# A change to a kernel

A Trainium2 kernel in Tile. Each change is traced through the code before it is run; then its result is given, and at the end why.

## The reference

~~~python
import math
import jax, jax.numpy as jnp
from jax import lax
import numpy as np
D_MODEL = 1024
BATCH = 1
SEQ = 1024
DEPTH = 2
N_META = 16
CHUNK = 64
N_PAD = (-N_META) % CHUNK
DN_HEADS = 4
DN_HEAD_DIM = 128
DN_WIDTH = DN_HEADS * DN_HEAD_DIM
SC_GROUPS = 4
SC_WIDTH = D_MODEL - DN_WIDTH
MIX_WIDTH = DN_WIDTH + SC_WIDTH
DN_CONV = 3
SC_CONV = 3
D_FF = ((-(-8 * D_MODEL // 3) + 255) // 256) * 256
RMS_EPS = 1e-6
L2_EPS = 1e-6
IN_SIZES = (3 * DN_WIDTH, DN_WIDTH, 2 * DN_HEADS, 2 * DN_HEADS, SC_WIDTH, SC_WIDTH, SC_WIDTH)
IN_WIDTH = 4 * DN_WIDTH + 4 * DN_HEADS + 3 * SC_WIDTH
kernel_name = "hymba_gdn_shortconv_encoder"
def rmsnorm(x, w):
    xf = x.astype(jnp.float32)
    y = xf * lax.rsqrt(jnp.mean(xf * xf, axis=-1, keepdims=True) + RMS_EPS)
    return (y * w.astype(jnp.float32)).astype(x.dtype)
def l2norm(x):
    xf = x.astype(jnp.float32)
    return xf * lax.rsqrt(jnp.sum(xf * xf, axis=-1, keepdims=True) + L2_EPS)
def depthwise_conv_centred(x, w):
    K, C = w.shape
    return lax.conv_general_dilated(
        x, w.astype(x.dtype)[:, None, :], window_strides=(1,),
        padding=[(K // 2, K // 2)], dimension_numbers=('NWC', 'WIO', 'NWC'),
        feature_group_count=C)
def chunk_gated_delta_rule(q, k, v, g, beta):
    Bsz, T, H, Dk = q.shape
    Dv = v.shape[-1]
    N = T // CHUNK
    def to_chunks(t):
        return jnp.swapaxes(t.reshape((Bsz, N, CHUNK) + t.shape[2:]), 2, 3)
    q = to_chunks(q) * (Dk ** -0.5)
    k = to_chunks(k)
    v = to_chunks(v)
    g = to_chunks(g)
    beta = to_chunks(beta)
    G = jnp.cumsum(g, axis=-1)
    incl = jnp.tril(jnp.ones((CHUNK, CHUNK), dtype=bool))
    strict = jnp.tril(jnp.ones((CHUNK, CHUNK), dtype=bool), -1)
    decay_mat = jnp.exp(jnp.where(incl, G[..., :, None] - G[..., None, :], -jnp.inf))
    kb = k * beta[..., None]
    vb = v * beta[..., None]
    M = jnp.where(strict, jnp.einsum('bnhid,bnhjd->bnhij', kb, k) * decay_mat, 0.0)
    A = M + jnp.eye(CHUNK, dtype=M.dtype)
    u = lax.linalg.triangular_solve(A, vb, left_side=True, lower=True, unit_diagonal=True)
    w = lax.linalg.triangular_solve(A, kb * jnp.exp(G)[..., None], left_side=True, lower=True,
                                    unit_diagonal=True)
    attn = jnp.einsum('bnhid,bnhjd->bnhij', q, k) * decay_mat
    q_dec = q * jnp.exp(G)[..., None]
    k_dec = k * jnp.exp(G[..., -1:] - G)[..., None]
    g_last = jnp.exp(G[..., -1])
    def step(S, inp):
        u_c, w_c, qd_c, kd_c, a_c, gl_c = inp
        v_new = u_c - jnp.einsum('bhcd,bhde->bhce', w_c, S)
        o = jnp.einsum('bhcd,bhde->bhce', qd_c, S) + jnp.einsum('bhij,bhje->bhie', a_c, v_new)
        S = S * gl_c[..., None, None] + jnp.einsum('bhcd,bhce->bhde', kd_c, v_new)
        return S, o
    S0 = jnp.zeros((Bsz, H, Dk, Dv), jnp.float32)
    xs = tuple(jnp.moveaxis(t, 1, 0) for t in (u, w, q_dec, k_dec, attn, g_last))
    _, o = lax.scan(step, S0, xs)
    o = jnp.transpose(o, (1, 0, 3, 2, 4))
    return o.reshape(Bsz, T, H, Dv)
def hybrid_mixer(h, w_in, conv_qkv_w, a_log, dt_bias, dn_norm_w, sc_conv_w, w_out):
    Bsz, L, _ = h.shape
    proj = h @ w_in.astype(h.dtype)
    idx = list(np.cumsum(IN_SIZES)[:-1])
    qkv, z, b_raw, a_raw, sc_b, sc_c, sc_h = jnp.split(proj, idx, axis=-1)
    qkv = jax.nn.silu(depthwise_conv_centred(qkv, conv_qkv_w))
    q, k, v = jnp.split(qkv, 3, axis=-1)
    q = l2norm(q.reshape(Bsz, L, DN_HEADS, DN_HEAD_DIM))
    k = l2norm(k.reshape(Bsz, L, DN_HEADS, DN_HEAD_DIM))
    v = v.reshape(Bsz, L, DN_HEADS, DN_HEAD_DIM).astype(jnp.float32)
    beta = jax.nn.sigmoid(b_raw.astype(jnp.float32)).reshape(Bsz, L, 2, DN_HEADS)
    g = -jnp.exp(a_log.astype(jnp.float32)) * jax.nn.softplus(
        a_raw.astype(jnp.float32).reshape(Bsz, L, 2, DN_HEADS) + dt_bias.astype(jnp.float32))
    def lpad(t):
        return jnp.pad(t, ((0, 0), (N_PAD, 0)) + ((0, 0),) * (t.ndim - 2))
    def flip(t):
        return jnp.flip(t, axis=1)
    qp, kp, vp, gp, bp = lpad(q), lpad(k), lpad(v), lpad(g), lpad(beta)
    o_fwd = chunk_gated_delta_rule(qp, kp, vp, gp[:, :, 0], bp[:, :, 0])
    o_bwd = flip(chunk_gated_delta_rule(flip(qp), flip(kp), flip(vp),
                                        flip(gp[:, :, 1]), flip(bp[:, :, 1])))
    o = (o_fwd + o_bwd)[:, N_PAD:]
    o = o * lax.rsqrt(jnp.mean(o * o, axis=-1, keepdims=True) + RMS_EPS)
    zf = z.astype(jnp.float32).reshape(Bsz, L, DN_HEADS, DN_HEAD_DIM)
    o = (o * dn_norm_w.astype(jnp.float32) * jax.nn.silu(zf)).reshape(Bsz, L, DN_WIDTH)
    o = o.astype(h.dtype)
    y_sc = sc_b * depthwise_conv_centred(sc_c * sc_h, sc_conv_w)
    mix = jnp.concatenate([o, y_sc], axis=-1)
    return mix @ w_out.astype(h.dtype)
def swiglu(h, w_gate_up, w_down):
    gate, up = jnp.split(h @ w_gate_up.astype(h.dtype), 2, axis=-1)
    return (jax.nn.silu(gate) * up) @ w_down.astype(h.dtype)
def setup_inputs(seed: int = 0) -> dict:
    key = jax.random.key(seed)
    ks = jax.random.split(key, 16)
    f32 = jnp.float32
    x = jax.random.normal(ks[0], (BATCH, SEQ, D_MODEL), f32)
    meta_tokens = jax.random.normal(ks[1], (N_META, D_MODEL), f32)
    norm1_w = 1.0 + 0.01 * jax.random.normal(ks[2], (DEPTH, D_MODEL), f32)
    w_in = jax.random.normal(ks[3], (DEPTH, D_MODEL, IN_WIDTH), f32) * D_MODEL ** -0.5
    conv_qkv_w = jax.random.normal(ks[4], (DEPTH, DN_CONV, 3 * DN_WIDTH), f32) * DN_CONV ** -0.5
    a_log = jnp.log(jax.random.uniform(ks[5], (DEPTH, 2, DN_HEADS), f32, minval=1.0, maxval=16.0))
    dt = jnp.exp(jax.random.uniform(ks[6], (DEPTH, 2, DN_HEADS), f32,
                                    minval=math.log(1e-3), maxval=math.log(1e-1)))
    dt_bias = dt + jnp.log(-jnp.expm1(-dt))
    dn_norm_w = 1.0 + 0.01 * jax.random.normal(ks[7], (DEPTH, DN_HEAD_DIM), f32)
    sc_conv_w = jax.random.normal(ks[8], (DEPTH, SC_CONV, SC_WIDTH), f32) * SC_CONV ** -0.5
    w_out = jax.random.normal(ks[9], (DEPTH, MIX_WIDTH, D_MODEL), f32) * MIX_WIDTH ** -0.5
    norm2_w = 1.0 + 0.01 * jax.random.normal(ks[10], (DEPTH, D_MODEL), f32)
    w_gate_up = jax.random.normal(ks[11], (DEPTH, D_MODEL, 2 * D_FF), f32) * D_MODEL ** -0.5
    w_down = jax.random.normal(ks[12], (DEPTH, D_FF, D_MODEL), f32) * D_FF ** -0.5
    final_norm_w = 1.0 + 0.01 * jax.random.normal(ks[13], (D_MODEL,), f32)
    return {"x": x, "meta_tokens": meta_tokens, "norm1_w": norm1_w, "w_in": w_in,
            "conv_qkv_w": conv_qkv_w, "a_log": a_log, "dt_bias": dt_bias,
            "dn_norm_w": dn_norm_w, "sc_conv_w": sc_conv_w, "w_out": w_out,
            "norm2_w": norm2_w, "w_gate_up": w_gate_up, "w_down": w_down,
            "final_norm_w": final_norm_w}
def reference(x, meta_tokens, norm1_w, w_in, conv_qkv_w, a_log, dt_bias, dn_norm_w,
              sc_conv_w, w_out, norm2_w, w_gate_up, w_down, final_norm_w):
    Bsz = x.shape[0]
    meta = jnp.broadcast_to(meta_tokens.astype(x.dtype)[None], (Bsz, N_META, D_MODEL))
    h = jnp.concatenate([meta, x], axis=1)
    for l in range(DEPTH):
        h = h + hybrid_mixer(rmsnorm(h, norm1_w[l]), w_in[l], conv_qkv_w[l], a_log[l],
                             dt_bias[l], dn_norm_w[l], sc_conv_w[l], w_out[l])
        h = h + swiglu(rmsnorm(h, norm2_w[l]), w_gate_up[l], w_down[l])
    h = rmsnorm(h, final_norm_w)
    return h[:, N_META:]
_drawn_inputs = setup_inputs
def setup_inputs(seed=0):
    import zlib
    import numpy as np
    out = dict(_drawn_inputs(seed))
    spreads = {}
    factors = {'meta_tokens': 2.865,
     'norm1_w': 3.116,
     'dn_norm_w': 8.0,
     'norm2_w': 6.153,
     'final_norm_w': 5.486}
    for name, (base, spread) in spreads.items():
        noise = np.random.default_rng([zlib.crc32(name.encode()), seed]).standard_normal(out[name].shape)
        drawn = base * np.exp(spread * noise) if base else spread * noise
        out[name] = __import__('jax').numpy.asarray(drawn.astype(out[name].dtype))
    for name, factor in factors.items():
        out[name] = (out[name] * factor).astype(out[name].dtype)
    return out
~~~

## The kernel

This version passes the check below. Parts that the changes do not touch are left out, as marked.

~~~python
from contextlib import ExitStack
import concourse.bass as bass
import concourse.tile as tile
from concourse import mybir
from concourse._compat import with_exitstack
F32 = mybir.dt.float32
F32R = mybir.dt.float32r
BF16 = mybir.dt.bfloat16
AF = mybir.ActivationFunctionType
ALU = mybir.AluOpType
DEPTH = 2
D = 1024
KT = 8
NMETA = 16
L = 1040
H = 4
HD = 128
FT = 22
# ... lines 19 to 26 left out
FULL = [(0, 348), (348, 694), (694, 1040)]
TAIL = [(16, 528), (528, 1040)]
LATE = [(14, 356), (356, 698), (698, 1040)]
NP = FT // 2
BLOCKS = (3, 3, 3, 2)
@with_exitstack
def trunk(ctx: ExitStack, tc: tile.TileContext, xT, w_in, w_ba, w_out, w_gu, w_dn,
          par_d, alog_d, dtb_d, cst_d, eye_d, out):
    nc = tc.nc
    sb = ctx.enter_context(tc.tile_pool(name="sb", bufs=1))
    wp = ctx.enter_context(tc.tile_pool(name="wp", bufs=3))
    dram = ctx.enter_context(tc.tile_pool(name="dram", bufs=1, space=bass.MemoryType.DRAM))
    psp = ctx.enter_context(tc.tile_pool(name="psp", bufs=2, space=bass.MemoryType.PSUM))
    cnt = [0]
    def nm(p):
        cnt[0] += 1
        return f"{p}_{cnt[0]}"
    def big(tag, dt=F32):
        return sb.tile([128, 4, L], dt, tag=tag, name=nm(tag))
    def row(tag, dt=F32, bufs=1):
        return sb.tile([128, L], dt, tag=tag, bufs=bufs, name=nm(tag))
    def t2k(tag):
        return sb.tile([128, 4, 128], F32, tag="ck2", bufs=5, name=nm(tag))
    def c4k(tag="c"):
        return sb.tile([128, L], F32, tag="c", bufs=2, name=nm(tag))
    def bank(tag):
        return psp.tile([128, 512], F32, tag=tag, bufs={"acc": 3, "a": 1, "f": 2, "b": 2}[tag], name=nm("p" + tag))
    def pa():
        return bank("a")
    turn = [0]
    def pacc():
        return bank("acc")
    def pwide():
        turn[0] += 1
        return bank(("acc", "f", "acc", "f", "acc")[turn[0] % 5])
    def pfirst():
        turn[0] += 1
        return bank(("f", "f", "acc")[turn[0] % 3])
    dep = mybir.DependencyInfo(mybir.DependencyClass.Sync, mybir.DependencyReason.DATA)
    def after(ins, prev):
        if prev is not None:
            tc.add_manual_dep(ins.ins, prev.ins.name, dep, reason="order")
        return ins
    def at_prio(p):
        tc.cur_priority = p
    mm = nc.tensor.matmul
    act = nc.scalar.activation
    tt = nc.vector.tensor_tensor
    stt = nc.vector.scalar_tensor_tensor
    ts = nc.vector.tensor_scalar
    ptt = nc.gpsimd.tensor_tensor
    dma = nc.sync.dma_start
    adma = nc.scalar.dma_start
    qdma = nc.gpsimd.dma_start
    par = sb.tile([128, P_W], F32, name="par")
    dma(par, par_d)
    ones = sb.tile([128, 128], F32, name="ones")
    nc.vector.memset(ones, 1.0)
    epsc = sb.tile([128, 1], F32, name="epsc")
    act(out=epsc, in_=ones[:, 0:1], func=AF.Copy, scale=EPS)
    spin = bank("a")
# ... lines 88 to 94 stand in the diff
        if raw is None:
            raw = wp.tile([128, WK, 128], F32, tag="raw", bufs=2, name=nm("raw"))
        dma(raw[:, 0:kk, :], src)
        lastw[0] = act(out=hi, in_=raw[:, 0:kk, :], func=AF.Copy)
        lastw[1] = tt(out=lo, in0=raw[:, 0:kk, :], in1=hi.bitcast(F32), op=ALU.subtract)
    def wload(src, nk):
        res = []
        step = min(nk, WK)
        for k0 in range(0, nk, step):
            kk = min(step, nk - k0)
            hi = wp.tile([128, WK, 128], F32R, tag="whi", name=nm("whi"))
            lo = wp.tile([128, WK, 128], F32R, tag="wlo", name=nm("wlo"))
            wsplit(src[:, k0:k0 + kk, :], hi[:, 0:kk, :], lo[:, 0:kk, :])
            for k in range(kk):
                res.append((hi[:, k, :], lo[:, k, :]))
        return res
    def dense_by_halves(ws, xs, chunks, evac, tags):
        banks = [bank(t) for t in tags]
        K = len(xs)
        for a in range(0, K, K // 2):
            for ps, (n0, n1) in zip(banks, chunks):
                for k in range(a, a + K // 2):
                    (wh, wl), (xh, xl) = ws[k], xs[k]
                    mm(ps[:, :n1 - n0], wh, xh[:, n0:n1], start=(k == 0), stop=False)
                    mm(ps[:, :n1 - n0], wh, xl[:, n0:n1], start=False, stop=False)
# ... lines 120 to 126 stand in the diff
    def dense(ws, xs, chunks, evac, pool=None):
        for (n0, n1) in chunks:
            n = n1 - n0
            ps = (pool or pacc)()
            K = len(xs)
            here = tc.cur_priority
            if mmp[0] is not None:
                at_prio(mmp[0])
            for k in range(K):
                (wh, wl), (xh, xl) = ws[k], xs[k]
                mm(ps[:, :n], wh, xh[:, n0:n1], start=(k == 0), stop=False)
                mm(ps[:, :n], wh, xl[:, n0:n1], start=False, stop=False)
                mm(ps[:, :n], wl, xh[:, n0:n1], start=False, stop=(k == K - 1))
            if mmp[0] is not None:
                mmp[0] = tc.cur_priority
                at_prio(here)
            here = tc.cur_priority
            if evp[0] is not None:
                at_prio(evp[0])
            evac(ps[:, :n], n0, n1)
# ... lines 147 to 153 stand in the diff
    def split_scaled(h, wcol, xh, xl):
        act(out=xh, in_=h, func=AF.Copy, scale=wcol)
        return stt(out=xl, in0=h, scalar=wcol, in1=xh.bitcast(F32), op0=ALU.mult, op1=ALU.subtract)
    def add_sq(h, ss, first, add=nc.vector.tensor_tensor, dve=False, prev=None):
        if first:
            after(act(out=ss, in_=h, func=AF.Square), prev)
        else:
            sq = c4k("sq")[:, 0:h.shape[1]]
            if dve:
                after(tt(out=sq, in0=h, in1=h, op=ALU.mult), prev)
            else:
                after(act(out=sq, in_=h, func=AF.Square), prev)
            add(out=ss, in0=ss, in1=sq, op=ALU.add)
    cols = {}
    spread = [None]
    def final_scale(parts):
        nt = sum(t.shape[1] for t in parts[0]) // 128
        ps = bank("a")
        for j in range(nt):
            for i, ts_ in enumerate(parts):
                t = ts_[j // 2][:, 128 * (j % 2):128 * (j % 2) + 128]
                mm(ps[:, j:j + 1], t, ones[:, 0:1], start=(i == 0), stop=(i == len(parts) - 1))
        r = sb.tile([128, 4], F32, tag="st", bufs=2, name=nm("rt"))[:, 0:nt]
        act(out=r, in_=ps[:, 0:nt], func=AF.Sqrt, scale=1.0 / D, bias=cols["eps"])
        nc.vector.reciprocal(out=r, in_=r)
        dg = t2k("dg")[:, 0:nt, :]
        spread[0] = tt(out=dg, in0=ident.unsqueeze(1).to_broadcast([128, nt, 128]), in1=r.unsqueeze(2).to_broadcast([128, nt, 128]), op=ALU.mult)
        bc = bank("b")
        for j in range(nt):
            mm(bc[:, 128 * j:128 * j + 128], ones, dg[:, j, :], start=True, stop=True)
        return bc[:, 0:128 * nt]
    def finish_bc(ss, n0, n1, dst, ps=None):
        e = (n1 - n0) // 4
        sums = ps is None
        ps = bank("a") if sums else ps
        for j in range(4 if sums else 0):
            mm(ps[32 * j:32 * j + 32, 0:e], ones[:, 0:32], ss[:, n0 + e * j:n0 + e * j + e], start=True, stop=True, skip_group_check=True)
        r = c4k("r")[:, 0:e]
        act(out=r, in_=ps[:, 0:e], func=AF.Sqrt, scale=1.0 / D, bias=cols["eps"])
        nc.vector.reciprocal(out=r, in_=r)
        dma(dst[:, 0:e], r.rearrange("(a b) c -> a b c", b=32)[:, 0, :])
        if 4 * e == L:
            dma(ss[:, n0:n1], dst.rearrange("a e -> (a e)").partition_broadcast(128))
        else:
            dma(ss[:, n0:n1].rearrange("p (a e) -> p a e", a=4), dst[:, 0:e].partition_broadcast(128))
    S = [(("a0", "a1", "a2"), "a3"), (("b0", "b1", "b2"), "b3")]
    def new_x(tags):
        (t0, t1, t2), r = tags
        A, B, C = big(t0, F32R), big(t1, F32R), big(t2, F32R)
        R = [row(r, F32R, 3) for _ in range(3)] + [row(r + "f", F32R)]
        return [(A[:, k, :], B[:, k, :]) for k in range(4)] + [(C[:, k, :], R[k]) for k in range(4)]
    x = new_x(S[0])
    h0 = [big(S[1][0][0]), big(S[1][0][1])]
    ss = row("rstd")
    hv = [h0[m // 4][:, m % 4, :] for m in range(KT)]
    lasts = []
    pre = {}
    for m in range(KT):
        cs = FULL if m == 0 else [(0, L)]
        for (n0, n1) in cs:
            dma(hv[m][:, n0:n1], xT[m][:, n0:n1])
# ... lines 215 to 231 left out
    jobs.extend([None, lambda: first_sums(0), lambda: first_sums(4)])
# ... lines 233 to 252 left out
    for l in range(DEPTH):
# ... lines 254 to 275 left out
        def conv(src, dst, wc, prev=None, a=0):
            b = a + 2 if a else 0
            after(act(out=dst[:, b:L], in_=src[:, b:L], func=AF.Copy, scale=pcol(wc + 1)), prev)
# ... lines 279 to 320 left out
                tt(out=sv[0][:, 36 * d:36 * d + 36].rearrange("p (c h) -> p c h", c=9), in0=psv[:, :, 1, 4 * d:4 * d + 4],
                   in1=dtb[:, l, 4 * d:4 * d + 4].unsqueeze(1).to_broadcast([128, 9, 4]), op=ALU.add)
                ts(out=sv[0][:, 72 + 36 * d:108 + 36 * d].rearrange("p (c h) -> p c h", c=9), in0=psv[:, :, 0, 4 * d:4 * d + 4], scalar1=-1.0, scalar2=None, op0=ALU.mult)
            act(out=sv[1], in_=sv[0], func=AF.Abs)
            act(out=sv[1], in_=sv[1], func=AF.Exp, scale=-1.0)
            ts(out=sv[2], in0=sv[1], scalar1=2.0, scalar2=None, op0=ALU.add)
            nc.vector.reciprocal(out=sv[2], in_=sv[2])
            tt(out=sv[1], in0=sv[1], in1=sv[2], op=ALU.mult)
            tt(out=sv[2], in0=sv[1], in1=sv[1], op=ALU.mult)
            ts(out=sv[3], in0=sv[2], scalar1=1.0 / 17.0, scalar2=None, op0=ALU.mult)
            for q in (15, 13, 11, 9, 7, 5, 3):
                stt(out=sv[3], in0=sv[3], scalar=1.0 / q, in1=sv[2], op0=ALU.add, op1=ALU.mult)
            stt(out=sv[3], in0=sv[3], scalar=1.0, in1=sv[1], op0=ALU.add, op1=ALU.mult)
            ts(out=sv[0], in0=sv[0], scalar1=0.0, scalar2=None, op0=ALU.max)
            stt(out=sv[0], in0=sv[3], scalar=2.0, in1=sv[0], op0=ALU.mult, op1=ALU.add)
            nA = scr[:, 600:608]
            act(out=nA, in_=alog[:, l, :], func=AF.Exp)
            ts(out=nA, in0=nA, scalar1=-1.0, scalar2=None, op0=ALU.mult)
            for d in range(2):
                tt(out=g[:, d], in0=sv[0][:, 36 * d:36 * d + 36].rearrange("p (c h) -> p c h", c=9),
                   in1=nA[:, 4 * d:4 * d + 4].unsqueeze(1).to_broadcast([128, 9, 4]), op=ALU.mult)
                ts(out=g[:, d, 0, :], in0=g[:, d, 0, :], scalar1=mask16, scalar2=None, op0=ALU.mult)
            psG = bank("b")
            for d in range(2):
                mm(psG[:, 36 * d:36 * d + 36], (utri, ltri)[d], fl(g)[:, 36 * d:36 * d + 36], start=True, stop=True)
            mm(psG[:, 72:144], ones, fl(g), start=True, stop=True)
            ts(out=fl(negG), in0=psG[:, 0:72], scalar1=-1.0, scalar2=None, op0=ALU.mult)
            psT = bank("b")
            nc.tensor.transpose(psT[0:72, 0:128], fl(negG), ident)
            grows = gt[0:72, 2, 0:128]
            nc.vector.tensor_copy(grows, psT[0:72, 0:128])
            dma(gd, grows)
            tt(out=fl(nGb), in0=fl(negG), in1=sv[0][:, 72:144], op=ALU.subtract)
            act(out=fl(negE), in_=psG[:, 0:72], func=AF.Exp)
            ts(out=fl(negE), in0=fl(negE), scalar1=-1.0, scalar2=None, op0=ALU.mult)
            tt(out=fl(bkd), in0=psG[:, 72:144], in1=fl(nGb), op=ALU.add)
            act(out=fl(bkd), in_=fl(bkd), func=AF.Exp)
            act(out=fl(gl), in_=psG[:, 72:144], func=AF.Exp)
            return g, negG, nGb, negE, gl, bkd
        kq = {"q": big(Y[0][1]), "k": big(Y[0][0])}
        QT, KTt = kq["q"], kq["k"]
        if last:
            nc.gpsimd.memset(QT[:, :, 0:16], 0.0)
        def normalise(dst, l2, r):
            r4 = row(Y[1] + "f")[:, 0:260]
            act(out=r4, in_=l2[:, 0:260], func=AF.Sqrt, scale=1.0, bias=epsc)
            nc.vector.reciprocal(out=r4, in_=r4)
            for h in range(H):
                qdma(rnd[r + h].rearrange("(a c) -> a c", a=4), r4.rearrange("(a b) c -> a b c", b=32)[:, h, :])
            for h in range(H):
                bc = c4k("bc")
                qdma(bc, rnd[r + h].partition_broadcast(128))
                tt(out=dst[:, h, :], in0=dst[:, h, :], in1=bc, op=ALU.mult)
        B = [slice(32 * b, 32 * b + 32) for b in range(4)]
        def to_tokens(src, half, col, q, prev=None):
            s0 = 16 + 512 * half
            kt = t2k("kt").rearrange("p a b -> p (a b)")
            after(nc.vector.transpose(out=kt, in_=src[:, s0:s0 + 512]), prev)
            for a in range(4):
                q(vkd[1 + 4 * half:5 + 4 * half, :, col[0], col[1] + 32 * a:col[1] + 32 * a + 32].rearrange("c (b i) j -> i (c b) j", i=32),
                  kt[B[a]].rearrange("i (t j) -> i t j", j=32))
# ... lines 382 to 392 stand in the diff
        dtd = dram.tile([9, 2, 128, 512], F32, name=nm("dtd"))
        Pd, Pv = [], []
        Z0 = P0
        def span(c):
            return (16, 0) if c == 0 else (128, 16 + 128 * (c - 1))
        ptm = []
        def chunk_p(c):
            if not Pd:
                Pd.extend(sb.tile([128, 4 * L], F32, tag=f"P{d}", name=nm("P")) for d in range(2))
                Pv.extend(p[:, 0:4096].rearrange("p (q i) -> p q i", i=128) for p in Pd)
                p_ = sb.tile([128, 4 * L], F32, tag=Y[0][2], name=nm("ptm"))
                ptm.extend(p_[:, 512 * i:512 * i + 512].rearrange("p (h i) -> p h i", h=4) for i in range(8))
            n, s0 = span(c)
            kk = bank("b").rearrange("p (h i) -> p h i", h=4)
            for h in range(H):
                mm(kk[0:n, h, 0:n], KTt[:, h, s0:s0 + n], KTt[:, h, s0:s0 + n], start=True, stop=True)
            for d in (dirs0 if c == 0 else (0, 1)):
                gr = ptm[(2 * c + d) % 8]
                qdma(gr[0:n, :, 0:n], gd[36 * d + 4 * c:36 * d + 4 * c + 4, 0:n].partition_broadcast(n))
                tt(out=gr[0:n, :, 0:n], in0=gr[0:n, :, 0:n], in1=off[0:n, d, 0:n].unsqueeze(1).to_broadcast([n, 4, n]), op=ALU.add)
                for h in range(H):
                    act(out=gr[0:n, h, 0:n], in_=gr[0:n, h, 0:n], func=AF.Exp, scale=-1.0, bias=nGb[0:n, d, c, h:h + 1])
                adma(dtd[c, d].rearrange("p (h i) -> p h i", h=4)[0:n, :, 0:n], gr[0:n, :, 0:n])
                dst = P0[d] if c == 0 else Pv[d][:, 4 * c - 4:4 * c, :]
                tt(out=dst, in0=kk[0:n, :, 0:n], in1=gr[0:n, :, 0:n], op=ALU.mult)
            if c == 8:
                mrow = row(Y[1] + "f")
                for d in dirs0:
                    meta(d, mrow[32 * d:32 * d + 4, 0:768].rearrange("p (w a b) -> p w a b", w=3, a=16))
        def meta(d, mt):
            Wm, Zm, Tm = (mt[:, i] for i in range(3))
            qdma(m0d[d, 0].rearrange("h j i -> j h i"), P0[d])
            qdma(Wm, m0d[d, 0])
            qdma(Zm, eye_d[0:4, :, :][:, 0:16, 0:16])
            for s in (range(15, 0, -1) if d == 0 else range(0, 15)):
                r0, r1, a0, a1 = (0, s, s, 16) if d == 0 else (s + 1, 16, 0, s + 1)
                sh = [4, r1 - r0, a1 - a0]
                ptt(out=Tm[:, r0:r1, a0:a1], in0=Wm[:, r0:r1, s:s + 1].to_broadcast(sh), in1=Zm[:, s:s + 1, a0:a1].to_broadcast(sh), op=ALU.mult)
                ptt(out=Zm[:, r0:r1, a0:a1], in0=Zm[:, r0:r1, a0:a1], in1=Tm[:, r0:r1, a0:a1], op=ALU.subtract)
            qdma(m0d[d, 1], Zm)
            qdma(P0[d], m0d[d, 1].rearrange("h j i -> j h i"))
        def chunk_a(c):
            n, s0 = span(c)
            qk = bank("b").rearrange("p (h i) -> p h i", h=4)
            low(lambda: [mm(qk[0:n, h, 0:n], KTt[:, h, s0:s0 + n], QT[:, h, s0:s0 + n], start=True, stop=True) for h in range(H)])
            if c > 0:
                raw = t2k("qk")
                act(out=raw, in_=qk, func=AF.Copy)
                dma(qkd[c], raw.rearrange("p a b -> p (a b)"))
                return
            for d in dirs0:
                dt_ = t2k("dt")
                adma(dt_[0:n, :, 0:n], dtd[c, d].rearrange("p (h i) -> p h i", h=4)[0:n, :, 0:n])
                tt(out=at0[d], in0=qk[0:n, :, 0:n], in1=dt_[0:n, :, 0:n], op=ALU.mult)
        tmp0 = []
        subs = {}
        Tm = None
        def sub_start():
            nonlocal Tm
            tmp0.append(big(Y[0][2]))
            Tm = sb.tile([128, 2, 128], F32, tag="off", name=nm("Tm")).rearrange("p a b -> p (a b)")
            v = [tmp0[0][:, i, 0:1024] for i in range(4)]
            for d in range(2):
# ... lines 456 to 461 left out
                subs[d] = W, Xi
        def substitute(d):
            W, Xi = subs[d]
            prev = subs.get("end")
            for j in (range(0, 31) if d == 0 else range(31, 0, -1)):
# ... lines 467 to 469 left out
                after(tt(out=t, in0=W[:, i0:i1, j:j + 1].to_broadcast(sh), in1=Xi[:, j:j + 1, a0:a1].to_broadcast(sh), op=ALU.mult), prev)
                prev = None
                subs["end"] = tt(out=Xi[:, i0:i1, a0:a1], in0=Xi[:, i0:i1, a0:a1], in1=t, op=ALU.subtract)
        def invert(d):
            P_ = Pv[d]
            W, Xi = subs[d]
# ... lines 476 to 480 left out
            for b in range(4):
                act(out=P_[B[b], :, B[b]], in_=ZB[B[b]], func=AF.Copy)
            pairs = [(0, 1), (2, 3)] if d == 0 else [(3, 2), (1, 0)]
            QS = tmp[:, 2, 0:1024].rearrange("p (q c) -> p q c", q=32)
            X64 = tmp[:, 0:2, :].rearrange("p a b -> p (a b)")[:, 0:2048].rearrange("p (q c) -> p q c", q=32)
            halves = [slice(0, 16), slice(16, 32)]
            def fb(c):
                return bank("fb"[d]).rearrange("p (q c) -> p q c", c=c)
            def first():
                for qs in halves:
                    ps = fb(32)
                    low(lambda: [mm(ps[B[s], q - qs.start, :], P_[B[f], q, B[s]], XB[B[f], q, :], start=True, stop=True, skip_group_check=True)
                                 for q in range(qs.start, qs.stop) for (f, s) in pairs])
                    for (f, s) in pairs:
                        act(out=QS[B[s], qs, :], in_=ps[B[s]], func=AF.Copy, scale=-1.0)
            def second():
                for qs in halves:
                    ps = fb(32)
                    low(lambda: [mm(ps[B[f], q - qs.start, :], QS[B[s], q, :], P_[B[s], q, B[s]], start=True, stop=True, skip_group_check=True)
                                 for q in range(qs.start, qs.stop) for (f, s) in pairs])
                    for (f, s) in pairs:
                        act(out=P_[B[f], qs, B[s]], in_=ps[B[f]], func=AF.Copy)
            def third():
                f, s = pairs[0]
                fo, so = 32 * (f % 2), 32 * (s % 2)
                for qs in halves:
                    ps = fb(32)
                    low(lambda: [mm(ps[B[s], q - qs.start, :], P_[B[s], q, B[s]], QS[B[s], q, :], start=True, stop=True) for q in range(qs.start, qs.stop)])
                    act(out=X64[B[s], qs, fo:fo + 32], in_=ps[B[s]], func=AF.Copy)
                    nc.vector.tensor_copy(X64[B[f], qs, fo:fo + 32], XB[B[f], qs, :])
                    nc.vector.tensor_copy(X64[B[s], qs, so:so + 32], XB[B[s], qs, :])
                    nc.vector.memset(X64[B[f], qs, so:so + 32], 0.0)
            F_, S_ = (slice(0, 64), slice(64, 128)) if d == 0 else (slice(64, 128), slice(0, 64))
            def merges(a, b):
                pa_, pb_ = (fb(64) if q is not None else None for q in (a, b))
                def products():
                    for q in range(8):
                        if a is not None:
                            mm(pa_[S_, q, :], P_[F_, 8 * a + q, S_], X64[F_, 8 * a + q, :], start=True, stop=True)
                        if b is not None:
                            mm(pb_[F_, q, :], X64[S_, 8 * b + q, :], P_[S_, 8 * b + q, S_], start=True, stop=True)
                low(products)
                if a is not None:
                    act(out=X64[S_, 8 * a:8 * a + 8, :], in_=pa_[S_], func=AF.Copy, scale=-1.0)
                if b is not None:
                    act(out=P_[F_, 8 * b:8 * b + 8, S_], in_=pb_[F_], func=AF.Copy)
            steps = [(0, None), (1, 0), (2, 1), (3, 2), (None, 3)]
            return [first, second, third] + [lambda a=a, b=b: merges(a, b) for a, b in steps]
        l2s = {}
        def sums(which, q, sq_):
            if which not in l2s:
                l2s[which] = bank("f")
            for j, (n0, n1) in enumerate([(260 * j, 260 * j + 260) for j in range(4)]):
                mm(l2s[which][32 * j:32 * j + 32, :n1 - n0], sel[:, 3 - q:35 - q], sq_[:, n0:n1], start=(q == 0), stop=(q == 3), skip_group_check=True)
            if q == 3 and which == "k":
                normalise(KTt, l2s["k"], 4)
            elif q == 3:
                query_lengths(l2s["q"])
        def query_lengths(l2):
            r4 = t2k("r4").rearrange("p a b -> p (a b)")[:, 0:260]
            nc.vector.tensor_copy(r4, l2[:, 0:260])
            for h in range(H):
                qdma(rnd[h].rearrange("(a c) -> a c", a=4), r4.rearrange("(a b) c -> a b c", b=32)[:, h, :])
            rows = t2k("rows").rearrange("p a b -> p (a b)")[0:36, 0:128]
            for h in range(H):
                qdma(rows[9 * h:9 * h + 1, 0:16], rnd[h:h + 1, 0:16])
                qdma(rows[9 * h + 1:9 * h + 9, :], rnd[h, 16:L].rearrange("(c p) -> c p", p=128))
            def turn():
                ps = pa()
                low(lambda: nc.tensor.transpose(ps[:, 0:36], rows, ident[0:36, 0:36]))
                ts(out=g[:, 0].rearrange("p c h -> p h c"), in0=ps[:, 0:36].rearrange("p (h c) -> p h c", h=4), scalar1=HD * EPS, scalar2=HD * EPS * EPS, op0=ALU.mult, op1=ALU.add)
            jobs.append(turn)
        def lengths(which, q, row_, buf):
            b = 16 if last and which == "q" else 0
            act(out=row_[:, b:L], in_=row_[:, b:L], func=AF.Silu)
            act(out=buf, in_=row_, func=AF.Square)
            jobs.append(lambda: sums(which, q, buf))
        seq = (4, 5, 6, 7, 0, 1, 2, 3)
        for pos, i in enumerate(seq):
            hh = pos % 4
            if pos == 2:
                gate_weights()
                evp[0] = base - 60000
            t = trow()
            late = pos < (2, 1)[l]
            if l > 0 and pos == 0:
                dense_by_halves(wload(w_in[l, i], KT), x, FULL, to_row_late(t), first_banks)
            else:
                inproj(i, to_row_late(t) if late else to_row(t), pfirst if l == 0 and pos == 1 else None, qchunks if i < 4 else FULL)
            def convolved(hi=None, lo=None, i=i, hh=hh, t=t, late=late):
                if late:
                    after(tt(out=t, in0=t, in1=rstd, op=ALU.mult), lo)
                dst = (QT if i < 4 else KTt)[:, hh, :]
                conv(t, dst, P_CV + 3 * i, hi, q0 if i < 4 else 0)
                if i >= 4:
                    lengths("k", hh, dst, t)
            if l == 0 and pos == 0:
                held = convolved
                continue
            if l == 0 and pos == 1:
                pre[seq[2]] = wload(w_in[l, seq[2]], KT)
                held(*lastw)
            convolved()
            if pos == 2:
                g, negG, nGb, negE, gl, bkd = gates()
            nxt = seq[pos + 1] if pos < 7 else 8
            if nxt not in pre:
                pre[nxt] = wload(w_in[l, nxt], KT)
            if pos == 3:
                jobs2.extend([None, None, None] + [lambda c=c: chunk_p(c) for c in range(9)])
        for hh in range(4):
            lengths("q", hh, QT[:, hh, :], c4k("sq"))
        qs_ = jobs[-4:]
        del jobs[-4:]
        jobs.extend([None, None, None, lambda: [f() for f in qs_]])
        assert not jobs2
        sub_start()
        substitute(0)
        mmp[0] = base + 1000000
        def z_tile(m):
            t = trow()
            inproj(12 + m, to_row(t), chunks=ochunks)
            t = t[:, o0:L]
            act(out=t, in_=t, func=AF.Silu)
            nc.gpsimd.tensor_scalar(out=t, in0=t, scalar1=pcol(P_DN), scalar2=1.0, op0=ALU.mult, op1=ALU.mult)
            dma(szd[m][:, o0:L], t)
        def low(f):
            here = tc.cur_priority
            at_prio(mmp[0])
            f()
            mmp[0] = tc.cur_priority
            at_prio(here)
        def v_store(i, v, c0):
            ps = pa()
            if c0 == 0:
                low(lambda: nc.tensor.transpose(ps[0:16, 0:128], v[:, 0:16], ident))
                vm = t2k("vm")[0:16, 0, :]
                here = tc.cur_priority
                at_prio(evp[0])
                nc.vector.tensor_copy(vm, ps[0:16, 0:128])
                evp[0] = tc.cur_priority
                at_prio(here)
                dma(vkd[0, 0:16, 0, i * 128:(i + 1) * 128], vm)
            else:
                vt = v[:, 16 + 128 * (c0 - 1):16 + 128 * (c0 + 3)]
                for c in range(4):
                    low(lambda: nc.tensor.transpose(ps[:, c * 128:(c + 1) * 128], vt[:, 128 * c:128 * c + 128], ident))
                act(out=vt, in_=ps, func=AF.Copy)
                adma(vkd[c0:c0 + 4, :, 0, i * 128:(i + 1) * 128].rearrange("c p e -> p c e"), vt.rearrange("p (c e) -> p c e", c=4))
# ... lines 630 to 638 stand in the diff
                jobs3.extend([None] * (2 * l) + invert(0))
            inproj(8 + i, to_row(t))
            v = trow() if i % 2 == 0 else row(Y[1] + "f")
            conv(t, v, P_CV + 3 * (8 + i))
            act(out=v, in_=v, func=AF.Silu)
            jobs.extend([lambda i=i, v=v, c0=c0: v_store(i, v, c0) for c0 in (0, 1, 5)])
        def sc_tile(i):
            t0 = trow()
            inproj(16 + 3 * i, to_row(t0), chunks=qchunks)
            ptt(out=t0[:, q0:L], in0=t0[:, q0:L], in1=rstd[:, q0:L], op=ALU.mult)
            def times(t):
                def f(ps, n0, n1):
                    tt(out=t[:, n0:n1], in0=ps, in1=t[:, n0:n1], op=ALU.mult)
                return f
            inproj(17 + 3 * i, times(t0), chunks=qchunks)
            t2 = trow()
            conv(t0, t2, P_SC + 3 * i, a=q0)
            if i < 3:
                t1 = trow()
                inproj(18 + 3 * i, to_row(t1), chunks=ochunks)
                ptt(out=t2[:, o0:L], in0=t2[:, o0:L], in1=t1[:, o0:L], op=ALU.mult)
                dma(yd[i][:, o0:L], t2[:, o0:L])
            else:
                ptt(out=t2[:, o0:L], in0=t2[:, o0:L], in1=rstd[:, o0:L], op=ALU.mult)
                inproj(18 + 3 * i, times(t2), chunks=ochunks)
            return t2
        y3 = None
        for j, q in enumerate((4, 5, 0, 6, 7, 1, 2, 3)):
            if j == 3:
                jobs3.extend(invert(1))
            if q < 4:
                y3 = sc_tile(q)
            else:
                z_tile(q - 4)
            if j == 0:
# ... lines 674 to 680 stand in the diff
        St = [t2k("S") for _ in range(2)]
        vvs = [c4k("vv") for _ in range(2)]
        bk = [[bank("f"), bank("f")], [bank("b"), bank("b")]]
        fin = row(Y[1] + "f")
        nfin = [0]
        done = set()
        def v4(t, p=128):
            return t[0:p].rearrange("p (h e) -> p h e", h=4)
        def scan_step(d, c, first, final):
            n = 16 if c == 0 else 128
            s0 = 0 if c == 0 else 16 + 128 * (c - 1)
            base = d * 2048
            V, K, A, Dt = (rec[:, base + 512 * i:base + 512 * i + 512].rearrange("p (h e) -> p h e", h=4) for i in range(4))
            need_o = not (c == 0 and d == 0)
            again = need_o and (c == 0 or c in done)
            Qs = [QT[:, h, s0:s0 + n] for h in range(4)]
            ob = None
            if again:
                ob = fin[:, 512 * (nfin[0] % 2):512 * (nfin[0] % 2) + 512]
                nfin[0] += 1
            dma(V[0:n].rearrange("p h e -> p (h e)"), vkd[c, 0:n, 0, :])
            if not final:
                dma(K[0:n].rearrange("p h e -> p (h e)"), vkd[c, 0:n, 1, :])
            if c > 0:
                dma(A.rearrange("p h e -> p (h e)"), qkd[c])
                dma(Dt.rearrange("p h e -> p (h e)"), dtd[c, d])
                Zs = [Pv[d][:, (c - 1) * 4 + h, :] for h in range(4)]
                As = [A[:, h, :] for h in range(4)]
                if again:
                    dma(ob, od[c])
            else:
                Zs = [Z0[d][:, h, :] for h in range(4)]
                As = [at0[d][:, h, :] for h in range(4)]
            b0, b1 = (v4(t) for t in bk[d])
            vv = vvs[d]
            vn, vs = v4(vv[:, 0:512]), v4(vv[:, 512:1024])
            if first:
                r = V
            else:
                ks = b0
                for h in range(H):
                    mm(ks[0:n, h, :], KTt[:, h, s0:s0 + n], St[d][:, h, :], start=True, stop=True)
                r = vn
                for h in range(H):
                    stt(out=r[0:n, h, :], in0=ks[0:n, h, :], scalar=negE[0:n, d, c, h:h + 1], in1=V[0:n, h, :], op0=ALU.mult, op1=ALU.add)
            vr = b1
            for h in range(H):
                mm(vr[0:n, h, :], Zs[h], r[0:n, h, :], start=True, stop=True)
            if c > 0:
                tt(out=A, in0=A, in1=Dt, op=ALU.mult)
            if need_o and not first:
                qs = b0
                for h in range(H):
                    mm(qs[0:n, h, :], Qs[h], St[d][:, h, :], start=True, stop=True)
                if again and c > 0:
                    for h in range(H):
                        o_ = v4(ob)[0:n, h, :]
                        stt(out=o_, in0=qs[0:n, h, :], scalar=negE[0:n, d, c, h:h + 1], in1=o_, op0=ALU.mult, op1=ALU.subtract)
                else:
                    e = negE[0:n, d, c, :].unsqueeze(2).to_broadcast([n, 4, 128])
                    tt(out=(v4(ob) if again else Dt)[0:n], in0=qs[0:n], in1=e, op=ALU.mult)
# ... lines 742 to 848 left out
        def half(ap, z):
# ... lines 850 to 863 left out
        def out_part(z, m):
            dense(out_weights(m), os_, hcut[z], add_h(m), pwide)
            v, sv = half(hr[m][:, o0:L], z), half(ss[:, o0:L], z)
# ... lines 867 to 877 left out
        def t_split(T, src, z, k0):
            hi, lo = (t[:, k0:k0 + 2, :].rearrange("p k (g e) -> p k g e", g=2) for t in T)
            s = half(src[:, k0:k0 + 2, o0:L], z)
            act(out=hi, in_=s, func=AF.Copy)
            tt(out=lo, in0=s, in1=hi.bitcast(F32), op=ALU.subtract)
        def hx(k, z):
            return half(hr[k][:, o0:L], z)
# ... lines 885 to 927 left out
        def part(t, z, j):
            v = half(t[:, o0:L], z)
# ... lines 930 to 1077 left out
        def b_load(fh, z, i):
# ... lines 1079 to 1081 left out
            dma(to.rearrange("p (g e) -> p g e", g=2), half(ad[NP * fh + i][:, o0:L], z))
# ... lines 1083 to 1132 left out
        for f in range(FT):
# ... lines 1134 to 1140 left out
            end = f == FT - 1
            if f >= NE:
                W["A11"] = w_op(A11)
            if end:
# ... lines 1145 to 1151 left out
            for n, a in ([("S3", A21), ("A22", A22), ("S4", s2t)] if end else
# ... lines 1153 to 1165 left out
            def p3(j):
                prod(ps["c", j], W["S4"], T["B22"], j, False)
                (gadd if end else gset)(ps["c", j], j)
            def p6(j):
                prod(ps["b", j], W["S2"], T["T2"], j, True)
                (gset if end else gadd)(ps["b", j], j)
# ... lines 1172 to 1186 left out
            if end:
# ... lines 1188 to 1201 left out
            if f < NP:
                tt(out=gv[:, 0:NB].rearrange("p (g e) -> p g e", g=2), in0=half(uv, 1), in1=half(uv, 0), op=ALU.subtract)
# ... lines 1204 to 1209 left out
        def squares(q, z):
            v, sv = hx(q, z), half(ss[:, o0:L], z)
# ... lines 1212 to 1220 left out
        def split_next(q, z):
            xh, xl = (half(t[:, o0:L], z) for t in x[q])
            split_scaled(hx(q, z), par[:, (l + 1) * P_L + P_N1 + q:(l + 1) * P_L + P_N1 + q + 1], xh, xl)
        def next_rows(q):
            if q == 0:
                x.clear()
                A = big(Y[0][0], F32R)
                x.extend((A[:, 2 * k, :], A[:, 2 * k + 1, :]) for k in range(2))
            elif q == 2:
                R = [row(Y[1], F32R, 3) for _ in range(3)] + [row(Y[1] + "f", F32R)]
                x.extend((R[2 * k], R[2 * k + 1]) for k in range(2))
            else:
                B, C = big(Y[0][1], F32R), big(Y[0][2], F32R)
                x.extend((t[:, 2 * k, :], t[:, 2 * k + 1, :]) for t in (B, C) for k in range(2))
# ... lines 1235 to 1264 left out
        def scaled(bc, pieces, rows=range(KT), prev=None):
            for m in rows[::2]:
                for q in (m, m + 1):
                    for i, (n0, n1) in enumerate(pieces):
                        v = hr[q][:, n0:n1]
                        after(tt(out=v, in0=bc[:, 256 * i:256 * i + 256], in1=v, op=ALU.mult), prev)
# ... lines 1271 to 1289 left out
        for u, (p, b, m) in enumerate(UNITS):
            if b == 1 and p in FIRST:
                dh, z = FIRST[p]
                q = 4 * dh + m
                after(dma(hx(q, z), half(hd[q][:, o0:L], z)), unit_end)
# ... lines 1295 to 1343 left out
def layout(**inp):
# ... lines 1345 to 1349 left out
    def tiles(w, kt):
        d, k, m = w.shape
        return np.ascontiguousarray(w.reshape(d, kt, 128, m // 128, 128).transpose(0, 3, 2, 1, 4))
# ... lines 1353 to 1405 left out
~~~

## The check

Each version is built for the chip and then run in the instruction-level simulator with its race detector on. The run must end, and the outputs must be finite and agree with the reference within bounds. A version can fail by a data race, a semaphore race, a deadlock, NaN or inf, wrong values, a read of memory that it has not written, or a refusal by the build. The simulator fills memory that was never written with NaN and refuses most reads of bytes that still belong to an earlier tile. Tile gives a tile its slot at its first write; tiles of one tag take their slots in the order in which the code first writes them, while other ready work may be reordered; a deadlock over slots is found when the kernel is built.

## Change 1, to the kernel above

~~~diff
--- before.py
+++ after.py
@@ -88,7 +88,7 @@
     [mm(spin[:, 0:128], ones, ones, start=True, stop=True) for _ in range(13)]
     mmp = [None]
     evp = [None]
-    jobs, jobs2, jobs3 = [], [], []
+    jobs, jobs2, jobs3, jobs4 = [], [], [], []
     lastw = [None, None]
     def wsplit(src, hi, lo, raw=None):
         kk = src.shape[1]
@@ -120,7 +120,7 @@
                     mm(ps[:, :n1 - n0], wl, xh[:, n0:n1], start=False, stop=(k == K - 1))
                 if a > 0:
                     evac(ps[:, :n1 - n0], n0, n1)
-                    for q in (jobs, jobs2, jobs3):
+                    for q in (jobs, jobs2, jobs3, jobs4):
                         f = q.pop(0) if q else None
                         if f is not None:
                             f()
@@ -147,7 +147,7 @@
             if evp[0] is not None:
                 evp[0] = tc.cur_priority
                 at_prio(here)
-            for q in (jobs, jobs2, jobs3):
+            for q in (jobs, jobs2, jobs3, jobs4):
                 f = q.pop(0) if q else None
                 if f is not None:
                     f()
@@ -382,11 +382,11 @@
         def k_turn(h, half):
             if half is None:
                 kt = t2k("kt")[:, :, 0:32]
-                after(nc.vector.transpose(out=kt, in_=KTt[:, :, 0:32]), subs["end"])
+                after(nc.vector.transpose(out=kt, in_=KTt[:, :, 0:32]), None)
                 for a in range(4):
                     dma(vkd[0, 0:16, 1, :].rearrange("i (h a j) -> a i h j", h=4, a=4)[a], kt[32 * a:32 * a + 16])
             else:
-                to_tokens(KTt[:, h, :], half, (1, 128 * h), dma, subs["end"])
+                to_tokens(KTt[:, h, :], half, (1, 128 * h), dma)
         at0 = [sb.tile([16, 4, 16], F32, tag=f"at0{d}", name=nm("at0")) for d in range(2)]
         P0 = [sb.tile([16, 4, 16], F32, tag=f"P0{d}", name=nm("P0")) for d in range(2)]
         dirs0 = [0] if last else [0, 1]
@@ -630,9 +630,9 @@
         ca = [0, 1, 8, 2, 7, 3, 6, 4, 5]
         for i in range(4):
             t = trow()
-            if i == 0:
+            if i == 3:
                 turns = [(0, None)] + [(h, half) for half in range(2) for h in range(H)]
-                jobs2.extend([lambda n=n: [k_turn(*a) for a in turns[2 * n:2 * n + 2]] for n in range(5)] + [None])
+                jobs4.extend([lambda a=a: k_turn(*a) for a in turns])
             if i == 2:
                 jobs2.extend([None if last and c == 0 else lambda c=c: chunk_a(c) for c in ca])
             if i == 3:
@@ -674,7 +674,7 @@
                 substitute(1)
         mmp[0] = None
         evp[0] = None
-        assert not (jobs or jobs2 or jobs3)
+        assert not (jobs or jobs2 or jobs3 or jobs4)
         top = tc.cur_priority
         rec = sb.tile([128, 4 * L], F32, tag=Y[0][2], name=nm("rec"))
         O = QT
~~~

### Trace

1. The hunks, in order.
- Line 91: a fourth list, `jobs4`.
- `dense_by_halves`: the pop loop also pops `jobs4`.
- `dense`: the same, one pop per chunk, after `evac`.
- `k_turn`: both calls lose `subs["end"]`, so the transposes lose their manual Sync edge. This touches tag `ck2` (`bufs=5`, `[128, 4, 128]` F32), `KTt`, and plane 1 of `vkd`.
- V loop: the nine turns move from `jobs2` at `i == 0` (five jobs of up to two turns, plus a None) to `jobs4` at `i == 3` (nine jobs of one turn).
- The closing assert also covers `jobs4`.

2. Does `jobs4` drain before the assert? It is filled at `i == 3`, ahead of `inproj(8 + i, to_row(t))`. The body of `inproj` is left out. `FULL` and `LATE` have three chunks and `TAIL` has two, so each call gives two or three pops.
- `inproj(11)` gives three pops if its default is `FULL`.
- The loop over `(4, 5, 0, 6, 7, 1, 2, 3)` holds four `z_tile` calls with one `inproj` each and four `sc_tile` calls with three each: 16 calls, at least 32 pops.
- Nine jobs are gone long before the assert.

3. Does `jobs2` still drain, and has its timing moved? In the old code six entries were added at `i == 0`. Three pops at `i == 0` and three at `i == 1` left the list empty at `i == 2`, matching the padding None. In the new code the list is empty from `assert not jobs2` until `i == 2`. The nine `chunk_a` jobs therefore pop at the same places in both versions: three at `inproj(10)`, three at `inproj(11)`, three in the next calls.

4. Pop order, with three pops per call (P1 is the first pop of `inproj(11)`). `jobs` is extended after each `inproj`, so `v_store(i)` pops during the following call.
- P1: `v_store(2, 0)` takes `vm`; `chunk_a(2)` takes `qk`; `jobs3`; turn `(0, None)` takes `kt`.
- P2: `v_store(2, 1)`; `chunk_a(7)`; turn `(0, 0)`.
- P3: `v_store(2, 5)`; `chunk_a(3)`; turn `(1, 0)`.
- P4 to P6 (`z_tile(0)`): `v_store(3, ·)`; `chunk_a` for 6, 4, 5; turns `(2, 0)`, `(3, 0)`, `(0, 1)`.
- P7 to P9: turns `(1, 1)`, `(2, 1)`, `(3, 1)`.
All nine turns appear once. With two-chunk `ochunks` the later ones slide by a call, with the same set.

5. Indices. Turn `(h, 0)` has `s0 = 16`, reads columns 16 to 528 and writes `vkd[1:5, :, 1, 128h + 32a ...]`. Turn `(h, 1)` has `s0 = 528`, reads 528 to 1040 and writes `vkd[5:9]`. Turn `(0, None)` writes `vkd[0, 0:16, 1, :]`. These expressions are untouched, and together they cover plane 1 for chunks 0 to 8. `to_tokens` has `prev=None` as default, and `after` returns `ins` when `prev` is None, so both shortened calls are valid Python.

6. Who writes `KTt` before the moved read, and does anything overwrite it? `conv` and the Silu in `lengths` write it, and `normalise(KTt, l2s["k"], 4)` scales it. That job is popped before `chunk_p`, which reads normalised `KTt`, and `chunk_p` is finished in program order by `assert not jobs2`. The turns are traced later still, so their tracked read follows the last scaling. No printed line between the V loop and the scan writes `KTt` or takes tag `Y[0][0]`; `scan_step` still reads `KTt[:, h, s0:s0 + n]`, so the tile is live past P9.

7. What did the removed edge protect? `subs["end"]` is the last VectorE subtract of `substitute(0)`, writing `Xi`. The transpose reads `KTt` and writes a fresh `kt`. `W` and `Xi` are formed in lines left out, from a block that allocates `tmp0` and `Tm`. The transpose shares no printed operand with them. The edge carried `reason="order"`: it kept the transposes behind the chain on VectorE and carried no data. Read-after-write from `normalise` to the transpose, and from the transpose to its four DMAs, comes from tile tracking and stays.

8. VectorE neighbours. Without the edge the transposes may be scheduled among the steps of `substitute(0)` or `substitute(1)`. The Trainium skill, "VectorE: DVE Perf Modes", describes a hang that needs an instruction with two SBUF inputs starting in different quadrants. In the chain, `W[:, ...]`, `Xi[:, ...]` are sliced with `:` on partitions, and the transpose has one input starting at partition 0. The chain's steps are linked through `t` and `Xi` in SBUF, so an interleaved transpose alters no value they carry. Tile adds the wait for that pattern where it arises.

9. Can tag `ck2` deadlock? First writes follow program order, and each needs one of five slots. Holders around P1 to P9:
- `vm`: written from `pa()` after a transpose of `v`, freed by its `dma` to `vkd`.
- `qk`: written from a `b` bank, freed by `dma(qkd[c], ...)`.
- `kt`: freed by four DMAs traced directly after the transpose.
- `rows`: freed by the PE transpose in `turn`. The q sums pop at the first pop of `inproj(9)`, `turn` soon after, all before P1.
Every printed holder is released by readers traced before the next `ck2` tile, apart from `rows`, which is already settled. A `kt` write needs only `KTt` and a slot whose readers come earlier in program order, so no cycle forms through it. The chain P1 `vm`, `qk`, `kt`, P2 `qk`, `kt` fills five slots, and P3 `qk` reuses whichever DMA source was released first.

10. Does `invert` hold `ck2` tiles across these pops? `QS` and `X64` are views of `tmp`; `tmp`, `XB` and `ZB` are defined in lines 476 to 480, left out. The printed widths (`tmp[:, 2, 0:1024]`, 32 by 32 per partition for `XB`) exceed a 512-element `ck2` tile, so they take no such slot.

11. The scan. `St` takes two `ck2` slots for the whole scan, first written after all `kt` tiles in program order. `dma(K[0:n]..., vkd[c, 0:n, 1, :])` is traced after the assert, so after all nine turns. The Trainium skill, "DMA: Bandwidth & Descriptors", says one queue does not order two DMAs. The order here comes from the semaphore Tile places on the tracked access of `vkd`, which depends on trace order, and that order is still writer before reader. The `v_store` writes go to plane 0 and the turn writes to plane 1: disjoint bytes. The allocation of `vkd` is left out.

12. Space. No tag, shape, `bufs` value or PSUM bank changes; the turns use no PSUM.

13. Weighing. No printed line yields a certain fault. The lists drain, plane 1 of `vkd` is fully written before the scan, and the removed edge ordered no data. The riskiest new access is the `kt` first write interleaved with `vm` and `qk` on `ck2`. It is closed by the `for a in range(4)` DMAs right after each transpose, which free the slot with no later dependency. A slot deadlock at build is the remaining possibility, and a small one. The version is expected to pass.

Verdict before the run: it passes the check (chance of passing: 88 in 100).

### Result

The version produced NaN or inf.

~~~text
NonfiniteError: pa_204_1805 has 448 nan elements, 9.722222222222223%
~~~

## Trying a fix

The message names a bank from `pa()` with 448 NaN elements, 9.7222 per cent, so 4608 were read: 128 × 36. That is `ps[:, 0:36]` in `turn`. Its source `rows` is `[36, 128]`, and for each of four heads `rows[9 * h:9 * h + 1, 0:16]` fills only 16 of 128 columns: 4 × 112 = 448 never written. Before the change the `kt` turns popped from `inproj(8)` on and wrote `ck2` slots ahead of `rows`, which likely inherited finite bytes. Moving the turns to `if i == 3:` lets `rows` come first, on likely fresh memory. A repair can define those columns before the transpose. Filling the whole tile starts at partition 0, and the DMAs then overwrite the real values; restoring the early turns would only hide the gap.

~~~diff
--- before.py
+++ after.py
@@ -543,4 +543,5 @@
                 qdma(rnd[h].rearrange("(a c) -> a c", a=4), r4.rearrange("(a b) c -> a b c", b=32)[:, h, :])
             rows = t2k("rows").rearrange("p a b -> p (a b)")[0:36, 0:128]
+            nc.gpsimd.memset(rows, 1.0)
             for h in range(H):
                 qdma(rows[9 * h:9 * h + 1, 0:16], rnd[h:h + 1, 0:16])
~~~

The fill covers all 36 × 128 elements the transpose reads, and tile tracking orders it before the eight DMAs into `rows`. The 448 padding values become a small positive constant in `g[:, 0]`, harmless if a left-out line takes a root or a reciprocal. No tile, slot or bank is added. The remaining risk is another tile of `ck2` that relied on old bytes, or a fault in the moved turns that the NaN stopped the run from reaching. Chance of passing: 88 in 100.

The patched version passed the check.

The run confirms that the undefined columns of `rows` were the fault and that no second one stood behind it, though the patched version was not run on a chip. The patch cures it: the transpose reads only defined bytes, in both layers, and the nine turns stay in `jobs4` at `i == 3`. The change keeps all it set out to do. That the slot was fresh remains inferred, since left-out lines may take `ck2` too.

## Why change 1 failed

The rule comes from the check: memory that was never written holds NaN, and a transpose reads its whole source, padding included. Before the change, with three pops in `inproj(8)`, six `kt` tiles came ahead of `rows` in program order, five of them written over all 512 columns, so the slot likely held finite leftovers; nothing printed shows why that stale read was not refused. Harm on a chip is unsettled here, because the later readers of `g[:, 0]` are left out.

The trace in hindsight. Step 9 listed `rows` and asked only about its slot: "`rows`: freed by the PE transpose in `turn`". It did not compare what is written with what is read. No step asked what taking the `kt` tiles away from `i == 0` did to later tiles of the tag; steps 4 to 11 followed only the new position.

Step 4 is also off. After three Nones, `jobs` pops the q sums first and later `turn`, so with three pops per call P1 to P3 are `v_store(1, 1)`, `v_store(1, 5)`, `v_store(2, 0)`. P4 to P6 are then `v_store(2, 1)`, `v_store(2, 5)`, `v_store(3, 0)`, not the three stores of `i == 3`. `vm` comes at P3, not P1, which alters the chain in step 9.

The slot deadlock of step 13 did not occur: the failing and the patched version both built. Step 13 was wrong to call that deadlock the remaining possibility, since the partial fill of `rows` and the transpose of all of it are both printed.

To carry over. When a change moves the first writes of a pool tag, go through every tile of that tag that now has other tiles before it and compare the region written with the region read; a partly filled tile may have passed only on what an earlier tile left in its slot.
